# A change to a kernel

A Trainium2 kernel in Tile for eight cores. Each change is traced through the code before it is run; then its result is given, and at the end why.

## The inputs

From the reference program:

~~~python
D_MODEL = 1024
BATCH = 1
SEQ = 1024
DEPTH = 1
MIX_WIDTH = D_MODEL
POOL_WIDTH = MIX_WIDTH // 2
POOL_WINDOWS = (2, 4, 8, 16)
N_POOL_GROUPS = len(POOL_WINDOWS)
POOL_GROUP_WIDTH = POOL_WIDTH // N_POOL_GROUPS
ATTN_WIDTH = MIX_WIDTH - POOL_WIDTH
HEAD_DIM = 64
N_HEADS = ATTN_WIDTH // HEAD_DIM
IN_WIDTH = POOL_WIDTH + 3 * ATTN_WIDTH + N_HEADS
D_FF = 4 * D_MODEL
BLOCK_Q = 128
LN_EPS = 1e-5
NEG_INF = -1e30
ALPHA = float((2.0 * DEPTH) ** 0.25)
BETA = float((8.0 * DEPTH) ** -0.25)
kernel_name = "hybrid_pool_fox_postnorm_trunk"
_drawn_inputs = setup_float32
def setup_float32(seed: int = 0) -> dict:
    key = jax.random.key(0)
    ks = jax.random.split(key, 12)
    f32 = jnp.float32
    x = jax.random.normal(ks[0], (BATCH, SEQ, D_MODEL), f32)
    w_in = jax.random.normal(ks[1], (DEPTH, D_MODEL, IN_WIDTH), f32) * D_MODEL ** -0.5
    col_scale = np.ones((IN_WIDTH,), np.float32)
    col_scale[:POOL_WIDTH] = BETA
    col_scale[POOL_WIDTH + 2 * ATTN_WIDTH:POOL_WIDTH + 3 * ATTN_WIDTH] = BETA
    w_in = w_in * jnp.asarray(col_scale)
    b_f = 3.0 + 0.5 * jax.random.normal(ks[2], (DEPTH, N_HEADS), f32)
    pool_w = jax.random.normal(ks[3], (DEPTH, N_POOL_GROUPS, POOL_GROUP_WIDTH, POOL_GROUP_WIDTH), f32) * POOL_GROUP_WIDTH ** -0.5
    pool_scale = 1.0 + 0.1 * jax.random.normal(ks[4], (DEPTH, POOL_WIDTH), f32)
    w_out = jax.random.normal(ks[5], (DEPTH, MIX_WIDTH, D_MODEL), f32) * (MIX_WIDTH ** -0.5 * BETA)
    ln1_g = 1.0 + 0.05 * jax.random.normal(ks[6], (DEPTH, D_MODEL), f32)
    ln1_b = 0.02 * jax.random.normal(ks[7], (DEPTH, D_MODEL), f32)
    w_mlp1 = jax.random.normal(ks[8], (DEPTH, D_MODEL, D_FF), f32) * D_MODEL ** -0.5
    w_mlp2 = jax.random.normal(ks[9], (DEPTH, D_FF, D_MODEL), f32) * (D_FF ** -0.5 * BETA)
    ln2_g = 1.0 + 0.05 * jax.random.normal(ks[10], (DEPTH, D_MODEL), f32)
    ln2_b = 0.02 * jax.random.normal(ks[11], (DEPTH, D_MODEL), f32)
    return {"x": x, "w_in": w_in, "b_f": b_f, "pool_w": pool_w, "pool_scale": pool_scale,
            "w_out": w_out, "ln1_g": ln1_g, "ln1_b": ln1_b, "w_mlp1": w_mlp1,
            "w_mlp2": w_mlp2, "ln2_g": ln2_g, "ln2_b": ln2_b}
def setup_float32(seed=0):
    import zlib
    import numpy as np
    out = dict(_drawn_inputs(seed))
    spreads = {}
    factors = {'b_f': 32.216, 'pool_scale': 3.062, 'ln1_b': 2.752, 'ln2_b': 2.835}
    for name, (base, spread) in spreads.items():
        noise = np.random.default_rng([zlib.crc32(name.encode()), seed]).standard_normal(out[name].shape)
        drawn = base * np.exp(spread * noise) if base else spread * noise
        out[name] = __import__('jax').numpy.asarray(drawn.astype(out[name].dtype))
    for name, factor in factors.items():
        out[name] = (out[name] * factor).astype(out[name].dtype)
    return out
def setup_inputs():
    return {k: jnp.asarray(v).astype(jnp.bfloat16) for k, v in setup_float32(0).items()}
~~~

## The kernel

This version passes the check below.

~~~python
import concourse.bass as bass
import concourse.tile as tile
from concourse import mybir
ACT = mybir.ActivationFunctionType
ALU = mybir.AluOpType
AX = mybir.AxisListType
BF = mybir.dt.bfloat16
F32 = mybir.dt.float32
I32 = mybir.dt.int32
GROUP = [list(range(8))]
ALPHA = float(2.0 ** 0.25)
EPS = 1e-5
NEG = -1e30
ALL = ("core_a", "core_b", "hbm")
NC = 4
def input_shard_spec():
    return {
        "b_f": (None, ALL),
        "pool_w": (None, ("core_a", "core_b"), None, "hbm"),
        "pool_scale": (None, ALL),
        "w_out": (None, None, ALL),
        "ln1_g": (None, ALL),
        "ln1_b": (None, ALL),
        "w_mlp1": (None, None, ALL),
        "w_mlp2": (None, ALL, None),
    }
def kernel(tc, ins, outs):
    nc = tc.nc
    ds = bass.ds
    x = ins["x"][0]
    w_in, w_out = ins["w_in"][0], ins["w_out"][0]
    b_f, pool_w, pool_scale = ins["b_f"][0], ins["pool_w"][0], ins["pool_scale"][0]
    g1, b1, g2, b2 = (ins[k][0] for k in ("ln1_g", "ln1_b", "ln2_g", "ln2_b"))
    w1, w2 = ins["w_mlp1"][0], ins["w_mlp2"][0]
    out = outs[0][0]
    from contextlib import ExitStack
    es = ExitStack()
    sb = es.enter_context(tc.tile_pool(name="sb", bufs=1))
    pp = es.enter_context(tc.tile_pool(name="pp", bufs=2, space=bass.MemoryType.PSUM))
    nc.scalar.preload_act_table_set("natural_log_exp_and_others")
    ident = sb.tile([128, 128], BF, name="ident")
    nc.gpsimd.memset(ident[:], 1.0)
    nc.gpsimd.affine_select(out=ident[:], in_=ident[:], compare_op=ALU.is_equal, fill=0.0, base=0, pattern=[[-1, 128]], channel_multiplier=1)
    xs = [sb.tile([128, 1024], BF, name=f"xs{i}") for i in range(8)]
    wqk = sb.tile([128, 8, 128], BF, name="wqk")
    wvf = sb.tile([128, 8, 65], BF, name="wvf")
    wu = sb.tile([128, 8, 128], BF, name="wu")
    pw = sb.tile([128, 64], BF, name="pw")
    bf_t = sb.tile([128, 1], BF, name="bf_t")
    cols = sb.tile([128, 3], BF, name="cols")
    wo = sb.tile([128, 8, 128], BF, name="wo")
    w1s = sb.tile([128, 8, 512], BF, name="w1s")
    w2s = sb.tile([128, 4, 1024], BF, name="w2s")
    gb2 = sb.tile([4, 2, 256], BF, name="gb2")
    win_v = w_in.rearrange("(c p) n -> p c n", p=128)
    wz = sb.tile([128, 512], BF, name="wz")
    nc.vector.memset(wz[:], 0.0)
    def ldx(i):
        nc.sync.dma_start(xs[i][:], x[128 * i:128 * i + 128, :])
    ldx(0)
    nc.sync.dma_start(bf_t[:], b_f.unsqueeze(0).to_broadcast([128, 1]))
    ldx(1)
    pid = nc.sync.partition_id()
    nc.sync.dma_start(wvf[:, :, 0:64], win_v[:, :, ds(pid * 64 + 1536, 64)])
    nc.sync.dma_start(wvf[:, :, 64:65], win_v[:, :, ds(pid + 2048, 1)])
    ldx(2)
    ldx(3)
    nc.sync.dma_start(wqk[:, :, 0:64], win_v[:, :, ds(pid * 64 + 512, 64)])
    nc.sync.dma_start(wqk[:, :, 64:128], win_v[:, :, ds(pid * 64 + 1024, 64)])
    ldx(4)
    ldx(5)
    nc.sync.dma_start(wu[:], win_v[:, :, ds((pid // 2) * 128, 128)])
    nc.sync.dma_start(pw[:], pool_w[0])
    ldx(6)
    ldx(7)
    nc.sync.dma_start(cols[0:64, 0:1], pool_scale.unsqueeze(1))
    nc.sync.dma_start(cols[:, 1:2], g1.unsqueeze(1))
    nc.sync.dma_start(cols[:, 2:3], b1.unsqueeze(1))
    nc.sync.dma_start(wo[0:64], w_out[0:512, :].rearrange("(h p) n -> p h n", p=64))
    nc.sync.dma_start(wo[64:128], w_out[512:1024, :].rearrange("(h p) n -> p h n", p=64))
    nc.sync.dma_start(w1s[:], w1.rearrange("(c p) n -> p c n", p=128))
    nc.sync.dma_start(w2s[:], w2.rearrange("(c p) n -> p c n", p=128))
    nc.sync.dma_start(gb2[:, 0, :], g2.rearrange("(b c) -> b c", b=4))
    nc.sync.dma_start(gb2[:, 1, :], b2.rearrange("(b c) -> b c", b=4))
    def psT(dt=BF):
        return pp.tile([128, 1024 if dt == BF else 512], dt, name="T")
    qT = sb.tile([128, 1024], BF, name="qT")
    kT = sb.tile([128, 1024], BF, name="kT")
    R = sb.tile([128, 8, 2, 64], BF, name="R")
    U = sb.tile([128, 8, 64], BF, name="U")
    tri = sb.tile([128, 128], F32, name="tri")
    onesf = sb.tile([128, 128], F32, name="onesf")
    mask12 = sb.tile([12, 4], BF, name="mask12")
    mneg = sb.tile([128, 128], BF, name="mneg")
    mnegT = sb.tile([128, 128], BF, name="mnegT")
    D0 = sb.tile([128, 128], BF, name="D0")
    D0f = sb.tile([128, 128], BF, name="D0f")
    D1 = sb.tile([128, 128], BF, name="D1")
    colf = sb.tile([128, 3], F32, name="colf")
    ssel = sb.tile([128, 2, 2], BF, name="ssel")
    csel = sb.tile([32, 2, 128], BF, name="csel")
    grpo = sb.tile([128, 128], F32, name="grpo")
    sel4 = sb.tile([4, 32, 4], BF, name="sel4")
    eps_t = sb.tile([128, 1], F32, name="eps_t")
    vpid = nc.vector.partition_id()
    def const_a():
        nc.gpsimd.memset(tri[:], 1.0)
        nc.gpsimd.affine_select(out=tri[:], in_=tri[:], compare_op=ALU.is_ge, fill=0.0, base=0, pattern=[[1, 128]], channel_multiplier=-1)
        nc.gpsimd.memset(mneg[:], 0.0)
        nc.gpsimd.affine_select(out=mneg[:], in_=mneg[:], compare_op=ALU.is_ge, fill=NEG, base=0, pattern=[[-1, 128]], channel_multiplier=1)
        nc.gpsimd.memset(mnegT[:], 0.0)
        nc.gpsimd.affine_select(out=mnegT[:], in_=mnegT[:], compare_op=ALU.is_ge, fill=NEG, base=0, pattern=[[1, 128]], channel_multiplier=-1)
        nc.gpsimd.memset(R[:, :, 0, :], 1.0)
        nc.gpsimd.memset(onesf[:], 1.0)
        nc.gpsimd.memset(qT[64:96, :], 1.0)
        nc.gpsimd.memset(kT[64:96, :], 0.0)
        nc.gpsimd.memset(kT[96:97, :], 1.0)
        nc.vector.tensor_tensor(mask12[:], ident[0:12, 0:4], ident[0:12, 4:8], ALU.add)
        nc.vector.tensor_tensor(mask12[:], mask12[:], ident[0:12, 8:12], ALU.add)
    def const_b():
        dif_i = sb.tile([128, 128], I32, name="dif_i")
        nc.gpsimd.iota(dif_i[:], pattern=[[1, 128]], base=0, channel_multiplier=-1)
        cnt_i = sb.tile([128, 128], I32, name="cnt_i")
        nc.gpsimd.iota(cnt_i[:], pattern=[[1, 128]], base=1, channel_multiplier=0)
        wtab = sb.tile([128, 4, 3], F32, name="wtab")
        for g in range(4):
            wn = 2 << g
            nc.gpsimd.memset(wtab[:, g, 0:1], float(wn))
            nc.gpsimd.memset(wtab[:, g, 1:2], 1.0 / wn)
            nc.gpsimd.memset(wtab[:, g, 2:3], float(wn - 128))
        wsel = sb.tile([128, 3], F32, name="wsel")
        nc.vector.tensor_copy(wsel[:].unsqueeze(1), wtab[:, ds(vpid // 2, 1), :])
        dif = sb.tile([128, 128], F32, name="dif")
        nc.vector.tensor_copy(dif[:], dif_i[:])
        cnt = sb.tile([128, 128], F32, name="cnt")
        nc.vector.tensor_copy(cnt[:], cnt_i[:])
        nc.vector.tensor_scalar(cnt[:], cnt[:], wsel[:, 0:1], None, ALU.min)
        nc.vector.reciprocal(cnt[:], cnt[:])
        dt_ = sb.tile([128, 128], F32, name="dt_")
        dt2 = sb.tile([128, 128], F32, name="dt2")
        nc.vector.tensor_scalar(dt_[:], dif[:], wsel[:, 0:1], None, ALU.is_lt)
        nc.vector.scalar_tensor_tensor(dt_[:], dif[:], 0.0, dt_[:], ALU.is_ge, ALU.mult)
        nc.vector.scalar_tensor_tensor(D0[:], dt_[:], wsel[:, 1:2], ident[:], ALU.mult, ALU.subtract)
        nc.vector.tensor_tensor(dt2[:], dt_[:], cnt[:], ALU.mult)
        nc.vector.tensor_tensor(D0f[:], dt2[:], ident[:], ALU.subtract)
        nc.vector.tensor_scalar(D1[:], dif[:], wsel[:, 2:3], wsel[:, 1:2], ALU.is_lt, ALU.mult)
        nc.vector.tensor_copy(colf[0:64, 0:1], cols[0:64, 0:1])
    def const_c():
        nc.vector.tensor_copy(colf[:, 1:3], cols[:, 1:3])
        nc.gpsimd.memset(ssel[:], 0.0)
        nc.gpsimd.memset(ssel[:, 0, 0:1], 1.0)
        nc.gpsimd.memset(ssel[:, 1, 1:2], 1.0)
        nc.gpsimd.memset(csel[:], 1.0 / 1024)
        for p in range(2):
            par = ident[0:32, 0:32].rearrange("q (r p a) -> q p r a", p=2, a=2)[:, p]
            red = sb.tile([32, 1], F32, name=f"par{p}")
            nc.vector.tensor_reduce(red[:], par, AX.XY, ALU.add)
            nc.vector.tensor_scalar(csel[:, p, :], csel[:, p, :], red[:], None, ALU.mult)
        nc.gpsimd.memset(eps_t[:], EPS)
    def const_d():
        nc.gpsimd.memset(grpo[:], 0.25)
        gv = grpo[:].rearrange("p (x b) -> p x b", b=4)
        nc.gpsimd.affine_select(out=gv, in_=gv, compare_op=ALU.is_ge, fill=0.0, base=0, pattern=[[-4, 32], [0, 4]], channel_multiplier=1)
        nc.gpsimd.affine_select(out=gv, in_=gv, compare_op=ALU.is_ge, fill=0.0, base=3, pattern=[[4, 32], [0, 4]], channel_multiplier=-1)
        nc.vector.tensor_copy(sel4[:], ident[0:4, 0:4].unsqueeze(1).to_broadcast([4, 32, 4]))
    xT = sb.tile([128, 8, 1024], BF, name="xT")
    fcol = sb.tile([128, 8], F32, name="fcol")
    inc = sb.tile([128, 8], F32, name="inc")
    def tr(s):
        pT = psT()
        for c in range(8):
            nc.tensor.transpose(pT[:, 128 * c:128 * c + 128], xs[s][:, 128 * c:128 * c + 128], ident[:])
        src = pT[:].rearrange("p (c r) -> p c r", c=8)
        dst = xT[:, :, 128 * s:128 * s + 128]
        nc.vector.tensor_copy(dst[:, 0:4], src[:, 0:4])
        nc.scalar.copy(dst[:, 4:8], src[:, 4:8])
    def vf(s):
        pr = pp.tile([128, 65], F32, name="O")
        for c in range(8):
            nc.tensor.matmul(pr[:], lhsT=xT[:, c, 128 * s:128 * s + 128], rhs=wvf[:, c, :], start=(c == 0), stop=(c == 7))
        nc.vector.tensor_copy(R[:, s, 1, :], pr[:, 0:64])
        nc.vector.tensor_scalar(fcol[:, s:s + 1], pr[:, 64:65], bf_t[:], None, ALU.add)
    def qk_half(n):
        pq = pp.tile([128, 512], F32, name="M")
        cs = slice(512 * n, 512 * n + 512)
        for c in range(8):
            nc.tensor.matmul(pq[:], lhsT=wqk[:, c, :], rhs=xT[:, c, cs], start=(c == 0), stop=(c == 7))
        nc.scalar.mul(qT[0:64, cs], pq[0:64, :], 0.125)
        nc.vector.tensor_copy(kT[0:64, cs], pq[64:128, :])
    gst = {}
    def gate_a(n):
        hs = slice(4 * n, 4 * n + 4)
        f = fcol[:, hs]
        a = sb.tile([128, 4], F32, name=f"a{n}")
        nc.vector.scalar_tensor_tensor(a[:], f, -1.0, f, ALU.mult, ALU.max)
        e = sb.tile([128, 4], F32, name=f"e{n}")
        nc.scalar.activation(e[:], a[:], ACT.Exp, scale=-1.0)
        nc.scalar.activation(e[:], e[:], ACT.Ln, bias=1.0)
        ls = sb.tile([128, 4], F32, name=f"ls{n}")
        nc.vector.scalar_tensor_tensor(ls[:], f, 0.0, e[:], ALU.min, ALU.subtract)
        init = inc[:, 3:4] if n else 0.0
        nc.vector.tensor_tensor_scan(inc[:, hs], ls[:], ls[:], init, ALU.add, ALU.bypass)
        pref = sb.tile([128, 4], F32, name=f"pref{n}")
        nc.vector.tensor_tensor(pref[:], inc[:, hs], ls[:], ALU.subtract)
        gst[n] = (ls, pref)
    def gate_b(n):
        ls, pref = gst[n]
        pcf = pp.tile([128, 4], F32, name="O")
        nc.tensor.matmul(pcf[:], lhsT=tri[:], rhs=ls[:], start=True, stop=False)
        nc.tensor.matmul(pcf[:], lhsT=onesf[:], rhs=pref[:], start=False, stop=True)
        ncf = sb.tile([128, 4], F32, name=f"ncf{n}")
        nc.vector.tensor_scalar(ncf[:], pcf[:], -1.0, None, ALU.mult)
        c3 = sb.tile([128, 12], BF, name=f"c3{n}")
        r3 = sb.tile([128, 4], F32, name=f"r3{n}")
        nc.vector.tensor_copy(c3[:, 0:4], ncf[:])
        nc.vector.tensor_tensor(r3[:], ncf[:], c3[:, 0:4], ALU.subtract)
        nc.vector.tensor_copy(c3[:, 4:8], r3[:])
        nc.vector.tensor_tensor(c3[:, 8:12], r3[:], c3[:, 4:8], ALU.subtract)
        gst[n] = c3
    def gate_c(n):
        c3 = gst[n]
        pc3 = pp.tile([12, 128], BF, name="O")
        nc.tensor.transpose(pc3[:], c3[:], ident[:])
        nc.vector.tensor_tensor(
            kT[64:76, 512 * n:512 * n + 512].rearrange("p (b j) -> p b j", b=4),
            pc3[:].unsqueeze(1).to_broadcast([12, 4, 128]),
            mask12[:].unsqueeze(2).to_broadcast([12, 4, 128]),
            ALU.mult,
        )
    wuT = sb.tile([128, 1024], BF, name="wuT")
    wcu = sb.tile([128, 8, 64], BF, name="wcu")
    def pool_w_t():
        pT = psT()
        for c in range(8):
            nc.tensor.transpose(pT[:, 128 * c:128 * c + 128], wu[:, c, :], ident[:])
        nc.vector.tensor_copy(wuT[:], pT[:])
    def pool_w_m():
        pc = pp.tile([128, 8, 64], F32, name="M")
        for c in range(8):
            nc.tensor.matmul(pc[:, c, :], lhsT=wuT[:, 128 * c:128 * c + 128], rhs=pw[:], start=(c == 0), stop=(c == 7), skip_group_check=True)
        nc.scalar.copy(wcu[:], pc[:])
    def pool_proj(half):
        pu = pp.tile([128, 4, 64], F32, name="O")
        for i in range(4):
            s = 4 * half + i
            for c in range(8):
                nc.tensor.matmul(pu[:, i, :], lhsT=xT[:, c, 128 * s:128 * s + 128], rhs=wcu[:, c, :], start=(i == 0 and c == 0), stop=(i == 3 and c == 7), skip_group_check=True)
        nc.scalar.copy(U[:, 4 * half:4 * half + 4, :], pu[:])
    NSEM = 5 * NC
    mixT = [sb.tile([128, 256], BF, name=f"mixT{c}") for c in range(NC)]
    mixG = [sb.tile([128, 8, 256], BF, name=f"mixG{c}") for c in range(NC)]
    stS = [sb.tile([2, 2, 256], BF, name=f"stS{c}") for c in range(NC)]
    stG = [sb.tile([32, 256], BF, name=f"stG{c}") for c in range(NC)]
    x1S = [sb.tile([128, 256], BF, name=f"x1S{c}") for c in range(NC)]
    x1G = [sb.tile([128, 8, 256], BF, name=f"x1G{c}") for c in range(NC)]
    part = [[sb.tile([128, 1024], BF, name=f"part{c}_{j}") for j in range(2)] for c in range(NC)]
    zr = [sb.tile([128, 8, 256], BF, name=f"zr{c}") for c in range(NC)]
    oS = [sb.tile([128, 256], BF, name=f"oS{c}") for c in range(NC)]
    oG = [sb.tile([128, 8, 256], BF, name=f"oG{c}") for c in range(NC)]
    shared = mixG + stG + x1G + zr + oG
    xTs = sb.tile([128, 1024], BF, name="xTs")
    gbB = sb.tile([128, 2, 256], F32, name="gbB")
    with tc.collective(replica_groups=GROUP, shared_outs=[t[:] for t in shared], sems=NSEM) as cc:
        sems = [cc.sems[5 * c:5 * c + 5] for c in range(NC)]
        nmx, pts = {}, {}
        def s_blk(b):
            qs = slice(128 * b, 128 * b + 128)
            nk = 128 * (b + 1)
            nms = []
            for n0 in range(0, nk, 512):
                n1 = min(n0 + 512, nk)
                last = n1 == nk
                pS = pp.tile([128, 512], F32, name="S")
                nc.tensor.matmul(pS[:, 0:n1 - n0], lhsT=qT[0:76, qs], rhs=kT[0:76, n0:n1], start=True, stop=not last)
                if last:
                    nc.tensor.matmul(pS[:, nk - 128 - n0:nk - n0], lhsT=ident[:], rhs=mneg[:], start=False, stop=True)
                nm = sb.tile([128, 1], F32 if nk > 512 else BF, name=f"nm{b}_{n0}")
                nc.vector.tensor_reduce(nm[:], pS[:, 0:n1 - n0], AX.X, ALU.max, negate=True)
                nms.append(nm)
            if len(nms) == 2:
                nm = sb.tile([128, 1], BF, name=f"nmc{b}")
                nc.vector.tensor_tensor(nm[:], nms[0][:], nms[1][:], ALU.min)
            nmx[b] = nm
        def nm_row(c):
            q0 = 256 * c
            pm = pp.tile([1, 256], F32, name="O")
            for j in range(2):
                nc.tensor.matmul(pm[:, 128 * j:128 * j + 128], lhsT=nmx[2 * c + j][:], rhs=ident[:], start=(j == 0), stop=(j == 1), skip_group_check=True)
            nc.vector.tensor_copy(qT[96:97, q0:q0 + 256], pm[:])
        def st(c, k2):
            q0 = 256 * c
            nkb = 2 * c + 2
            if k2 == 0:
                pts[c] = sb.tile([128, 8, 256], BF, name="PT", bufs=2)
            PT = pts[c]
            pST = pp.tile([128, 2, 256], F32, name="S")
            for kb in (k2, k2 + 1):
                sl = slice(128 * kb, 128 * kb + 128)
                lastk = kb == nkb - 1
                qq = slice(q0 + 128, q0 + 256) if lastk else slice(q0, q0 + 256)
                dst = pST[:, 1, 0:128] if lastk else pST[:, kb - k2, :]
                nc.tensor.matmul(dst, lhsT=kT[0:97, sl], rhs=qT[0:97, qq], start=(kb == k2), stop=(kb == k2 + 1 and k2 + 2 < nkb), skip_group_check=True)
            if k2 + 2 == nkb:
                nc.tensor.matmul(pST[:, 0, 0:128], lhsT=ident[:], rhs=mnegT[:], start=False, stop=False, skip_group_check=True)
                nc.tensor.matmul(pST[:, 1, 0:128], lhsT=ident[:], rhs=mnegT[:], start=False, stop=True, skip_group_check=True)
                w = 384
            else:
                w = 512
            nc.scalar.activation(PT[:, k2:k2 + 2, :].rearrange("p a b -> p (a b)")[:, 0:w], pST[:].rearrange("p a b -> p (a b)")[:, 0:w], ACT.Exp)
        def pv(c):
            PT = pts[c]
            nkb = 2 * c + 2
            pO = pp.tile([128, 256], F32, name="O")
            for kb in range(nkb):
                lhsT = R[:, kb, :, :].rearrange("p a b -> p (a b)")
                if kb < nkb - 1:
                    nc.tensor.matmul(pO[:], lhsT=lhsT, rhs=PT[:, kb, :], start=(kb == 0), stop=False, skip_group_check=True)
                else:
                    nc.tensor.matmul(pO[:, 128:256], lhsT=lhsT, rhs=PT[:, kb, 0:128], start=False, stop=True, skip_group_check=True)
            rec = sb.tile([128, 256], F32, name="rec", bufs=2)
            nc.scalar.activation(rec[64:128, :], pO[0:64, :], ACT.Ln)
            nc.scalar.activation(rec[64:128, :], rec[64:128, :], ACT.Exp, scale=-1.0)
            nc.vector.tensor_tensor(mixT[c][64:128, :], pO[64:128, :], rec[64:128, :], ALU.mult)
        def pool_mix(c):
            pY = pp.tile([64, 256], F32, name="O")
            for j in range(2):
                b = 2 * c + j
                o_ = pY[:, 128 * j:128 * j + 128]
                nc.tensor.matmul(o_, lhsT=U[:, b, :], rhs=(D0f if b == 0 else D0)[:], start=(j == 0), stop=False, skip_group_check=True)
                if b:
                    nc.tensor.matmul(o_, lhsT=U[:, b - 1, :], rhs=D1[:], start=False, stop=(j == 1), skip_group_check=True)
            nc.vector.tensor_scalar(mixT[c][0:64, :], pY[:], colf[0:64, 0:1], None, ALU.mult)
        def send_mix(c):
            i = cc.remote_dma_broadcast_einops(mixG[c][:], mixT[c][:], remote_sem=sems[c][0], repeat="R p f -> S p R f")
            cc.wait_inc(sems[c][0], i, acquire=[mixG[c][:]])
        ys = {}
        def w_stage(c):
            pW = pp.tile([128, 256], F32, name="M")
            for h in range(8):
                nc.tensor.matmul(pW[:], lhsT=wo[:, h, :], rhs=mixG[c][:, h, :], start=(h == 0), stop=(h == 7))
            y = sb.tile([128, 256], F32, name="y", bufs=2)
            nc.vector.scalar_tensor_tensor(y[:], xTs[:, 256 * c:256 * c + 256], ALPHA, pW[:], ALU.mult, ALU.add)
            yb = sb.tile([128, 256], BF, name="yb", bufs=2)
            nc.vector.tensor_copy(yb[:], y[:])
            yq = sb.tile([128, 256], BF, name="yq", bufs=2)
            nc.scalar.activation(yq[:], y[:], ACT.Square)
            ys[c] = (y, yb, yq)
        def w_stat(c):
            y, yb, yq = ys[c]
            ps = pp.tile([2, 256], F32, name="M")
            nc.tensor.matmul(ps[:], lhsT=ssel[:, 0, :], rhs=yb[:], start=True, stop=False)
            nc.tensor.matmul(ps[:], lhsT=ssel[:, 1, :], rhs=yq[:], start=False, stop=True)
            nc.vector.tensor_copy(stS[c][:, 0, :], ps[:])
            nc.vector.tensor_tensor(stS[c][:, 1, :], ps[:], stS[c][:, 0, :], ALU.subtract)
            i = cc.remote_dma_broadcast_einops(stG[c][:], stS[c][:], remote_sem=sems[c][1], repeat="R p a f -> S (R p a) f")
            cc.wait_inc(sems[c][1], i, acquire=[stG[c][:]])
        def ln1_stage(c):
            y = ys[c][0]
            pm = pp.tile([128, 2, 256], F32, name="M")
            for k in range(2):
                nc.tensor.matmul(pm[:, k, :], lhsT=csel[:, k, :], rhs=stG[c][:], start=(k == 0), stop=(k == 1), skip_group_check=True)
            mu2 = sb.tile([128, 256], F32, name="mu2", bufs=2)
            nc.scalar.activation(mu2[:], pm[:, 0, :], ACT.Square)
            t = sb.tile([128, 256], F32, name="t", bufs=2)
            nc.vector.tensor_tensor(t[:], y[:], pm[:, 0, :], ALU.subtract)
            var = sb.tile([128, 256], F32, name="var", bufs=2)
            nc.vector.tensor_tensor(var[:], pm[:, 1, :], mu2[:], ALU.subtract)
            nc.vector.tensor_scalar(var[:], var[:], 0.0, None, ALU.max)
            nc.scalar.activation(var[:], var[:], ACT.Ln, bias=eps_t[:])
            nc.scalar.activation(var[:], var[:], ACT.Exp, scale=-0.5)
            nc.vector.tensor_tensor(t[:], t[:], var[:], ALU.mult)
            nc.vector.tensor_scalar(x1S[c][:], t[:], colf[:, 1:2], colf[:, 2:3], ALU.mult, ALU.add)
            i = cc.remote_dma_broadcast_einops(x1G[c][:], x1S[c][:], remote_sem=sems[c][2], repeat="R p f -> S p R f")
            cc.wait_inc(sems[c][2], i, acquire=[x1G[c][:]])
        xrow = {}
        def resid(c):
            pT = pp.tile([128, 2, 128], BF, name="T")
            xr = sb.tile([128, 2, 128], BF, name="xr", bufs=2)
            for j in range(2):
                nc.tensor.transpose(pT[:, j, :], x1S[c][:, 128 * j:128 * j + 128], ident[:])
            nc.scalar.mul(xr[:], pT[:], ALPHA)
            xrow[c] = xr
        hts = {}
        def mlp1(c, f2):
            if f2 == 0:
                hts[c] = sb.tile([128, 4, 256], BF, name="hT", bufs=2)
            hT = hts[c]
            pH = pp.tile([128, 2, 256], F32, name="S")
            for i in range(2):
                f = 2 * f2 + i
                for k in range(8):
                    nc.tensor.matmul(pH[:, i, :], lhsT=w1s[:, k, 128 * f:128 * f + 128], rhs=x1G[c][:, k, :], start=(i == 0 and k == 0), stop=(i == 1 and k == 7), skip_group_check=True)
            rl = sb.tile([128, 2, 256], BF, name="rl", bufs=2)
            nc.scalar.activation(rl[:], pH[:], ACT.Relu)
            nc.vector.tensor_tensor(hT[:, 2 * f2:2 * f2 + 2, :], rl[:], rl[:], ALU.mult)
        def mlp2(c, j):
            hT = hts[c]
            for n in range(2):
                pz = pp.tile([128, 512], F32, name="T")
                for f in range(4):
                    nc.tensor.matmul(pz[:], lhsT=hT[:, f, 128 * j:128 * j + 128], rhs=w2s[:, f, 512 * n:512 * n + 512], start=(f == 0), stop=(f == 3))
                if n:
                    nc.scalar.copy(part[c][j][:, 512:1024], pz[:])
                else:
                    nc.vector.tensor_copy(part[c][j][:, 0:512], pz[:])
            pd = part[c][j][:].rearrange("p (s q) -> p s q", s=8)[:, ds(vpid, 1), :]
            nc.vector.tensor_tensor(pd, pd, xrow[c][:, j:j + 1, :], ALU.add)
            rs_tot[c] = rs_tot.get(c, 0) + cc.remote_dma_broadcast_einops(
                zr[c][64 * j:64 * j + 64, :, :], part[c][j][:].rearrange("p (b q) -> p b q", b=4), remote_sem=sems[c][3],
                rearrange="R (S a) b c -> S (a b) R c")
            if j:
                cc.wait_inc(sems[c][3], rs_tot[c], acquire=[zr[c][:]])
        rs_tot = {}
        def mlp(c):
            mlp1(c, 0)
            mlp1(c, 1)
            mlp2(c, 0)
            mlp2(c, 1)
        l2 = {}
        def ln2_a(c):
            pz = pp.tile([128, 256], F32, name="O")
            for r in range(8):
                nc.tensor.matmul(pz[:], lhsT=ident[:], rhs=zr[c][:, r, :], start=(r == 0), stop=(r == 7))
            st = sb.tile([128, 6], F32, name="st", bufs=2)
            nc.vector.bn_stats(st[:], pz[:])
            mv = sb.tile([128, 2], F32, name="mv", bufs=2)
            l2[c] = (pz, mv)
            nc.vector.bn_aggr(mv[:], st[:])
            nc.vector.scalar_tensor_tensor(mv[:, 1:2], mv[:, 0:1], mv[:, 0:1], mv[:, 1:2], ALU.mult, ALU.add)
        def ln2_b(c):
            pz, mv = l2[c]
            pg = pp.tile([128, 2], F32, name="O")
            nc.tensor.matmul(pg[:], lhsT=grpo[:], rhs=mv[:], start=True, stop=True)
            mg = sb.tile([128, 2], F32, name="mg", bufs=2)
            nc.vector.tensor_copy(mg[:], pg[:])
            m2 = sb.tile([128, 1], F32, name="m2", bufs=2)
            nc.vector.tensor_tensor(m2[:], mg[:, 0:1], mg[:, 0:1], ALU.mult)
            nc.vector.tensor_scalar(m2[:], mg[:, 1:2], m2[:], 0.0, ALU.subtract, ALU.max)
            nc.scalar.activation(m2[:], m2[:], ACT.Ln, bias=eps_t[:])
            nc.scalar.activation(m2[:], m2[:], ACT.Exp, scale=-0.5)
            o1 = sb.tile([128, 256], F32, name="o1", bufs=2)
            nc.vector.scalar_tensor_tensor(o1[:], pz[:], mg[:, 0:1], gbB[:, 0, :], ALU.subtract, ALU.mult)
            nc.vector.scalar_tensor_tensor(oS[c][:], o1[:], m2[:], gbB[:, 1, :], ALU.mult, ALU.add)
            i = cc.remote_dma_broadcast_einops(oG[c][:], oS[c][:], remote_sem=sems[c][4], repeat="R p f -> S p R f")
            cc.wait_inc(sems[c][4], i, acquire=[oG[c][:]])
            for j in range(2):
                r0 = 256 * c + 128 * j
                dst = out[r0:r0 + 128, :].rearrange("(S a) (b q) -> (a b) S q", S=8, b=4)
                (nc.sync if j else nc.scalar).dma_start(dst, oG[c][64 * j:64 * j + 64, :, :])
        es2 = ExitStack()
        es2.enter_context(tc.manual_schedule(engines={mybir.EngineType.PE}))
        pw0 = pp.tile([128, 512], F32, name="S")
        for i in range(5):
            nc.tensor.matmul(pw0[:], lhsT=wz[:, 0:128], rhs=wz[:], start=(i == 0), stop=(i == 4))
        tr(0)
        tr(1)
        vf(0)
        vf(1)
        tr(2)
        vf(2)
        tr(3)
        vf(3)
        const_a()
        gate_a(0)
        qk_half(0)
        tr(4)
        gate_b(0)
        vf(4)
        tr(5)
        vf(5)
        gate_c(0)
        s_blk(0)
        s_blk(1)
        pool_w_t()
        s_blk(2)
        s_blk(3)
        nm_row(0)
        tr(6)
        st(0, 0)
        nm_row(1)
        pool_w_m()
        vf(6)
        st(1, 0)
        st(1, 2)
        tr(7)
        pv(0)
        pool_proj(0)
        const_b()
        pv(1)
        vf(7)
        pool_mix(0)
        send_mix(0)
        gate_a(1)
        qk_half(1)
        nc.vector.tensor_copy(xTs[:].unsqueeze(1), xT[:, ds(vpid, 1), :])
        pool_mix(1)
        send_mix(1)
        gate_b(1)
        pool_proj(1)
        const_c()
        gate_c(1)
        s_blk(4)
        s_blk(5)
        w_stage(0)
        nm_row(2)
        s_blk(6)
        w_stat(0)
        s_blk(7)
        st(2, 0)
        w_stage(1)
        st(2, 2)
        nm_row(3)
        st(2, 4)
        ln1_stage(0)
        w_stat(1)
        st(3, 0)
        pv(2)
        pool_mix(2)
        send_mix(2)
        st(3, 2)
        st(3, 4)
        st(3, 6)
        ln1_stage(1)
        pv(3)
        pool_mix(3)
        send_mix(3)
        resid(0)
        w_stage(2)
        const_d()
        mlp1(0, 0)
        w_stat(2)
        w_stage(3)
        mlp1(0, 1)
        w_stat(3)
        ln1_stage(2)
        resid(1)
        mlp2(0, 0)
        ln1_stage(3)
        mlp2(0, 1)
        pgb = pp.tile([128, 2, 256], F32, name="M")
        nc.tensor.matmul(pgb[:].rearrange("p a b -> p (a b)"), lhsT=sel4[:].rearrange("p a b -> p (a b)"), rhs=gb2[:].rearrange("p a b -> p (a b)"), start=True, stop=True)
        nc.scalar.copy(gbB[:], pgb[:])
        mlp1(1, 0)
        mlp1(1, 1)
        resid(2)
        resid(3)
        mlp2(1, 0)
        ln2_a(0)
        mlp2(1, 1)
        ln2_b(0)
        mlp1(2, 0)
        mlp1(2, 1)
        ln2_a(1)
        mlp2(2, 0)
        ln2_b(1)
        mlp2(2, 1)
        mlp1(3, 0)
        mlp1(3, 1)
        ln2_a(2)
        mlp2(3, 0)
        ln2_b(2)
        mlp2(3, 1)
        ln2_a(3)
        ln2_b(3)
        es2.close()
    es.close()
~~~

## The check

Each version is built for the chip and then run in the instruction-level simulator with its race detector on. The run must end, and the outputs must be finite and agree with the reference within bounds. A version can fail by a data race, a semaphore race, a deadlock, NaN or inf, wrong values, a read of memory that it has not written, or a refusal by the build. The simulator fills memory that was never written with NaN and refuses most reads of bytes that still belong to an earlier tile. Tile gives a tile its slot at its first write; tiles of one tag take their slots in the order in which the code first writes them, while other ready work may be reordered; a deadlock over slots is found when the kernel is built. The race detector takes semaphore waits and drains, with what follows from them, as order. Queue order serves between TensorE's matmuls and transposes, except in the row-tile case below; on another engine it does not order a compute instruction's write after an earlier compute instruction's read, whatever the distance. It also counts as data races, when nothing orders them, two engines on one PSUM bank and 32-partition quadrant, reads included; two matmuls from different row tiles of one tiling mode into one bank and quadrant; and two Pool instructions in which different Q7 cores both read or both write the same 16 partitions, the cores being counted from each operand's start partition. A wait on an engine's compute instruction covers its earlier compute instructions. Most reads of SBUF or PSUM bytes last written under another tensor's name are refused, padding included.

## Change 1, to the kernel above

~~~diff
--- before.py
+++ after.py
@@ -53,6 +53,7 @@
     w2s = sb.tile([128, 4, 1024], BF, name="w2s")
     gb2 = sb.tile([4, 2, 256], BF, name="gb2")
     win_v = w_in.rearrange("(c p) n -> p c n", p=128)
+    vpid = nc.vector.partition_id()
     wz = sb.tile([128, 512], BF, name="wz")
     nc.vector.memset(wz[:], 0.0)
     def ldx(i):
@@ -69,10 +70,10 @@
     nc.sync.dma_start(wqk[:, :, 64:128], win_v[:, :, ds(pid * 64 + 1024, 64)])
     ldx(4)
     ldx(5)
+    ldx(6)
+    ldx(7)
     nc.sync.dma_start(wu[:], win_v[:, :, ds((pid // 2) * 128, 128)])
     nc.sync.dma_start(pw[:], pool_w[0])
-    ldx(6)
-    ldx(7)
     nc.sync.dma_start(cols[0:64, 0:1], pool_scale.unsqueeze(1))
     nc.sync.dma_start(cols[:, 1:2], g1.unsqueeze(1))
     nc.sync.dma_start(cols[:, 2:3], b1.unsqueeze(1))
@@ -102,67 +103,66 @@
     grpo = sb.tile([128, 128], F32, name="grpo")
     sel4 = sb.tile([4, 32, 4], BF, name="sel4")
     eps_t = sb.tile([128, 1], F32, name="eps_t")
-    vpid = nc.vector.partition_id()
-    def const_a():
-        nc.gpsimd.memset(tri[:], 1.0)
-        nc.gpsimd.affine_select(out=tri[:], in_=tri[:], compare_op=ALU.is_ge, fill=0.0, base=0, pattern=[[1, 128]], channel_multiplier=-1)
-        nc.gpsimd.memset(mneg[:], 0.0)
-        nc.gpsimd.affine_select(out=mneg[:], in_=mneg[:], compare_op=ALU.is_ge, fill=NEG, base=0, pattern=[[-1, 128]], channel_multiplier=1)
-        nc.gpsimd.memset(mnegT[:], 0.0)
-        nc.gpsimd.affine_select(out=mnegT[:], in_=mnegT[:], compare_op=ALU.is_ge, fill=NEG, base=0, pattern=[[1, 128]], channel_multiplier=-1)
-        nc.gpsimd.memset(R[:, :, 0, :], 1.0)
-        nc.gpsimd.memset(onesf[:], 1.0)
-        nc.gpsimd.memset(qT[64:96, :], 1.0)
-        nc.gpsimd.memset(kT[64:96, :], 0.0)
-        nc.gpsimd.memset(kT[96:97, :], 1.0)
-        nc.vector.tensor_tensor(mask12[:], ident[0:12, 0:4], ident[0:12, 4:8], ALU.add)
-        nc.vector.tensor_tensor(mask12[:], mask12[:], ident[0:12, 8:12], ALU.add)
+    g_ = nc.gpsimd
+    dif_i = sb.tile([128, 128], I32, name="dif_i")
+    g_.iota(dif_i[:], pattern=[[1, 128]], base=0, channel_multiplier=-1)
+    cnt_i = sb.tile([128, 128], I32, name="cnt_i")
+    g_.iota(cnt_i[:], pattern=[[1, 128]], base=1, channel_multiplier=0)
+    wtab = sb.tile([128, 4, 3], F32, name="wtab")
+    for g in range(4):
+        wn = 2 << g
+        g_.memset(wtab[:, g, 0:1], float(wn))
+        g_.memset(wtab[:, g, 1:2], 1.0 / wn)
+        g_.memset(wtab[:, g, 2:3], float(wn - 128))
+    g_.memset(R[:, :, 0, :], 1.0)
+    g_.memset(tri[:], 1.0)
+    g_.affine_select(out=tri[:], in_=tri[:], compare_op=ALU.is_ge, fill=0.0, base=0, pattern=[[1, 128]], channel_multiplier=-1)
+    g_.memset(onesf[:], 1.0)
+    g_.memset(kT[64:96, :], 0.0)
+    g_.memset(kT[96:97, :], 1.0)
+    g_.memset(qT[64:96, :], 1.0)
+    g_.memset(mneg[:], 0.0)
+    g_.affine_select(out=mneg[:], in_=mneg[:], compare_op=ALU.is_ge, fill=NEG, base=0, pattern=[[-1, 128]], channel_multiplier=1)
+    g_.memset(mnegT[:], 0.0)
+    g_.affine_select(out=mnegT[:], in_=mnegT[:], compare_op=ALU.is_ge, fill=NEG, base=0, pattern=[[1, 128]], channel_multiplier=-1)
+    g_.memset(ssel[:], 0.0)
+    g_.memset(ssel[:, 0, 0:1], 1.0)
+    g_.memset(ssel[:, 1, 1:2], 1.0)
+    g_.memset(csel[:], 1.0 / 1024)
+    g_.memset(eps_t[:], EPS)
+    g_.memset(grpo[:], 0.25)
+    gv = grpo[:].rearrange("p (x b) -> p x b", b=4)
+    g_.affine_select(out=gv, in_=gv, compare_op=ALU.is_ge, fill=0.0, base=0, pattern=[[-4, 32], [0, 4]], channel_multiplier=1)
+    g_.affine_select(out=gv, in_=gv, compare_op=ALU.is_ge, fill=0.0, base=3, pattern=[[4, 32], [0, 4]], channel_multiplier=-1)
+    nc.vector.tensor_tensor(mask12[:], ident[0:12, 0:4], ident[0:12, 4:8], ALU.add)
+    nc.vector.tensor_tensor(mask12[:], mask12[:], ident[0:12, 8:12], ALU.add)
+    nc.vector.tensor_copy(sel4[:], ident[0:4, 0:4].unsqueeze(1).to_broadcast([4, 32, 4]))
+    dif = sb.tile([128, 128], F32, name="dif")
+    nc.vector.tensor_copy(dif[:], dif_i[:])
+    cnt = sb.tile([128, 128], F32, name="cnt")
+    nc.vector.tensor_copy(cnt[:], cnt_i[:])
+    wsel = sb.tile([128, 3], F32, name="wsel")
+    dt_ = sb.tile([128, 128], F32, name="dt_")
+    dt2 = sb.tile([128, 128], F32, name="dt2")
     def const_b():
-        dif_i = sb.tile([128, 128], I32, name="dif_i")
-        nc.gpsimd.iota(dif_i[:], pattern=[[1, 128]], base=0, channel_multiplier=-1)
-        cnt_i = sb.tile([128, 128], I32, name="cnt_i")
-        nc.gpsimd.iota(cnt_i[:], pattern=[[1, 128]], base=1, channel_multiplier=0)
-        wtab = sb.tile([128, 4, 3], F32, name="wtab")
-        for g in range(4):
-            wn = 2 << g
-            nc.gpsimd.memset(wtab[:, g, 0:1], float(wn))
-            nc.gpsimd.memset(wtab[:, g, 1:2], 1.0 / wn)
-            nc.gpsimd.memset(wtab[:, g, 2:3], float(wn - 128))
-        wsel = sb.tile([128, 3], F32, name="wsel")
         nc.vector.tensor_copy(wsel[:].unsqueeze(1), wtab[:, ds(vpid // 2, 1), :])
-        dif = sb.tile([128, 128], F32, name="dif")
-        nc.vector.tensor_copy(dif[:], dif_i[:])
-        cnt = sb.tile([128, 128], F32, name="cnt")
-        nc.vector.tensor_copy(cnt[:], cnt_i[:])
         nc.vector.tensor_scalar(cnt[:], cnt[:], wsel[:, 0:1], None, ALU.min)
-        nc.vector.reciprocal(cnt[:], cnt[:])
-        dt_ = sb.tile([128, 128], F32, name="dt_")
-        dt2 = sb.tile([128, 128], F32, name="dt2")
         nc.vector.tensor_scalar(dt_[:], dif[:], wsel[:, 0:1], None, ALU.is_lt)
         nc.vector.scalar_tensor_tensor(dt_[:], dif[:], 0.0, dt_[:], ALU.is_ge, ALU.mult)
         nc.vector.scalar_tensor_tensor(D0[:], dt_[:], wsel[:, 1:2], ident[:], ALU.mult, ALU.subtract)
+        nc.vector.tensor_scalar(D1[:], dif[:], wsel[:, 2:3], wsel[:, 1:2], ALU.is_lt, ALU.mult)
+    def const_b2():
+        nc.vector.reciprocal(cnt[:], cnt[:])
         nc.vector.tensor_tensor(dt2[:], dt_[:], cnt[:], ALU.mult)
         nc.vector.tensor_tensor(D0f[:], dt2[:], ident[:], ALU.subtract)
-        nc.vector.tensor_scalar(D1[:], dif[:], wsel[:, 2:3], wsel[:, 1:2], ALU.is_lt, ALU.mult)
+    def const_c():
         nc.vector.tensor_copy(colf[0:64, 0:1], cols[0:64, 0:1])
-    def const_c():
         nc.vector.tensor_copy(colf[:, 1:3], cols[:, 1:3])
-        nc.gpsimd.memset(ssel[:], 0.0)
-        nc.gpsimd.memset(ssel[:, 0, 0:1], 1.0)
-        nc.gpsimd.memset(ssel[:, 1, 1:2], 1.0)
-        nc.gpsimd.memset(csel[:], 1.0 / 1024)
         for p in range(2):
             par = ident[0:32, 0:32].rearrange("q (r p a) -> q p r a", p=2, a=2)[:, p]
             red = sb.tile([32, 1], F32, name=f"par{p}")
             nc.vector.tensor_reduce(red[:], par, AX.XY, ALU.add)
             nc.vector.tensor_scalar(csel[:, p, :], csel[:, p, :], red[:], None, ALU.mult)
-        nc.gpsimd.memset(eps_t[:], EPS)
-    def const_d():
-        nc.gpsimd.memset(grpo[:], 0.25)
-        gv = grpo[:].rearrange("p (x b) -> p x b", b=4)
-        nc.gpsimd.affine_select(out=gv, in_=gv, compare_op=ALU.is_ge, fill=0.0, base=0, pattern=[[-4, 32], [0, 4]], channel_multiplier=1)
-        nc.gpsimd.affine_select(out=gv, in_=gv, compare_op=ALU.is_ge, fill=0.0, base=3, pattern=[[4, 32], [0, 4]], channel_multiplier=-1)
-        nc.vector.tensor_copy(sel4[:], ident[0:4, 0:4].unsqueeze(1).to_broadcast([4, 32, 4]))
     xT = sb.tile([128, 8, 1024], BF, name="xT")
     fcol = sb.tile([128, 8], F32, name="fcol")
     inc = sb.tile([128, 8], F32, name="inc")
@@ -180,11 +180,16 @@
             nc.tensor.matmul(pr[:], lhsT=xT[:, c, 128 * s:128 * s + 128], rhs=wvf[:, c, :], start=(c == 0), stop=(c == 7))
         nc.vector.tensor_copy(R[:, s, 1, :], pr[:, 0:64])
         nc.vector.tensor_scalar(fcol[:, s:s + 1], pr[:, 64:65], bf_t[:], None, ALU.add)
-    def qk_half(n):
-        pq = pp.tile([128, 512], F32, name="M")
+    pqs = {}
+    def qk_half(n, part):
         cs = slice(512 * n, 512 * n + 512)
-        for c in range(8):
+        if part == 0:
+            pqs[n] = pp.tile([128, 512], F32, name="M")
+        pq = pqs[n]
+        for c in range(4 * part, 4 * part + 4):
             nc.tensor.matmul(pq[:], lhsT=wqk[:, c, :], rhs=xT[:, c, cs], start=(c == 0), stop=(c == 7))
+        if part == 0:
+            return
         nc.scalar.mul(qT[0:64, cs], pq[0:64, :], 0.125)
         nc.vector.tensor_copy(kT[0:64, cs], pq[64:128, :])
     gst = {}
@@ -196,6 +201,11 @@
         e = sb.tile([128, 4], F32, name=f"e{n}")
         nc.scalar.activation(e[:], a[:], ACT.Exp, scale=-1.0)
         nc.scalar.activation(e[:], e[:], ACT.Ln, bias=1.0)
+        gst[n] = e
+    def gate_a2(n):
+        hs = slice(4 * n, 4 * n + 4)
+        f = fcol[:, hs]
+        e = gst[n]
         ls = sb.tile([128, 4], F32, name=f"ls{n}")
         nc.vector.scalar_tensor_tensor(ls[:], f, 0.0, e[:], ALU.min, ALU.subtract)
         init = inc[:, 3:4] if n else 0.0
@@ -320,6 +330,10 @@
             rec = sb.tile([128, 256], F32, name="rec", bufs=2)
             nc.scalar.activation(rec[64:128, :], pO[0:64, :], ACT.Ln)
             nc.scalar.activation(rec[64:128, :], rec[64:128, :], ACT.Exp, scale=-1.0)
+            pos[c] = (pO, rec)
+        pos = {}
+        def pv2(c):
+            pO, rec = pos[c]
             nc.vector.tensor_tensor(mixT[c][64:128, :], pO[64:128, :], rec[64:128, :], ALU.mult)
         def pool_mix(c):
             pY = pp.tile([64, 256], F32, name="O")
@@ -368,6 +382,10 @@
             nc.vector.tensor_scalar(var[:], var[:], 0.0, None, ALU.max)
             nc.scalar.activation(var[:], var[:], ACT.Ln, bias=eps_t[:])
             nc.scalar.activation(var[:], var[:], ACT.Exp, scale=-0.5)
+            l1[c] = (t, var)
+        l1 = {}
+        def ln1_b(c):
+            t, var = l1[c]
             nc.vector.tensor_tensor(t[:], t[:], var[:], ALU.mult)
             nc.vector.tensor_scalar(x1S[c][:], t[:], colf[:, 1:2], colf[:, 2:3], ALU.mult, ALU.add)
             i = cc.remote_dma_broadcast_einops(x1G[c][:], x1S[c][:], remote_sem=sems[c][2], repeat="R p f -> S p R f")
@@ -392,6 +410,10 @@
                     nc.tensor.matmul(pH[:, i, :], lhsT=w1s[:, k, 128 * f:128 * f + 128], rhs=x1G[c][:, k, :], start=(i == 0 and k == 0), stop=(i == 1 and k == 7), skip_group_check=True)
             rl = sb.tile([128, 2, 256], BF, name="rl", bufs=2)
             nc.scalar.activation(rl[:], pH[:], ACT.Relu)
+            rls[c, f2] = rl
+        rls = {}
+        def sq(c, f2):
+            rl, hT = rls[c, f2], hts[c]
             nc.vector.tensor_tensor(hT[:, 2 * f2:2 * f2 + 2, :], rl[:], rl[:], ALU.mult)
         def mlp2(c, j):
             hT = hts[c]
@@ -440,6 +462,9 @@
             nc.scalar.activation(m2[:], m2[:], ACT.Exp, scale=-0.5)
             o1 = sb.tile([128, 256], F32, name="o1", bufs=2)
             nc.vector.scalar_tensor_tensor(o1[:], pz[:], mg[:, 0:1], gbB[:, 0, :], ALU.subtract, ALU.mult)
+            l2[c] = (o1, m2)
+        def ln2_c(c):
+            o1, m2 = l2[c]
             nc.vector.scalar_tensor_tensor(oS[c][:], o1[:], m2[:], gbB[:, 1, :], ALU.mult, ALU.add)
             i = cc.remote_dma_broadcast_einops(oG[c][:], oS[c][:], remote_sem=sems[c][4], repeat="R p f -> S p R f")
             cc.wait_inc(sems[c][4], i, acquire=[oG[c][:]])
@@ -448,119 +473,143 @@
                 dst = out[r0:r0 + 128, :].rearrange("(S a) (b q) -> (a b) S q", S=8, b=4)
                 (nc.sync if j else nc.scalar).dma_start(dst, oG[c][64 * j:64 * j + 64, :, :])
         es2 = ExitStack()
-        es2.enter_context(tc.manual_schedule(engines={mybir.EngineType.PE}))
+        E = mybir.EngineType
+        es2.enter_context(tc.manual_schedule(engines={E.PE, E.DVE, E.Activation, E.Pool}))
         pw0 = pp.tile([128, 512], F32, name="S")
-        for i in range(5):
-            nc.tensor.matmul(pw0[:], lhsT=wz[:, 0:128], rhs=wz[:], start=(i == 0), stop=(i == 4))
+        for i in range(7):
+            nc.tensor.matmul(pw0[:], lhsT=wz[:, 0:128], rhs=wz[:], start=(i == 0), stop=(i == 6))
         tr(0)
         tr(1)
         vf(0)
         vf(1)
+        const_b()
         tr(2)
         vf(2)
         tr(3)
         vf(3)
-        const_a()
         gate_a(0)
-        qk_half(0)
+        qk_half(0, 0)
+        gate_a2(0)
+        gate_b(0)
+        qk_half(0, 1)
         tr(4)
-        gate_b(0)
+        gate_c(0)
+        tr(5)
         vf(4)
-        tr(5)
-        vf(5)
-        gate_c(0)
         s_blk(0)
         s_blk(1)
-        pool_w_t()
+        vf(5)
         s_blk(2)
         s_blk(3)
+        tr(6)
         nm_row(0)
-        tr(6)
+        vf(6)
+        tr(7)
+        nm_row(1)
         st(0, 0)
-        nm_row(1)
+        vf(7)
+        gate_a(1)
+        st(1, 0)
+        qk_half(1, 0)
+        st(1, 2)
+        gate_a2(1)
+        pool_w_t()
+        pv(0)
+        gate_b(1)
         pool_w_m()
-        vf(6)
-        st(1, 0)
-        st(1, 2)
-        tr(7)
-        pv(0)
+        qk_half(1, 1)
+        const_b2()
+        gate_c(1)
+        pv2(0)
         pool_proj(0)
-        const_b()
+        const_c()
         pv(1)
-        vf(7)
         pool_mix(0)
         send_mix(0)
-        gate_a(1)
-        qk_half(1)
-        nc.vector.tensor_copy(xTs[:].unsqueeze(1), xT[:, ds(vpid, 1), :])
+        s_blk(4)
+        s_blk(5)
+        pv2(1)
         pool_mix(1)
         send_mix(1)
-        gate_b(1)
+        nm_row(2)
+        nc.vector.tensor_copy(xTs[:].unsqueeze(1), xT[:, ds(vpid, 1), :])
         pool_proj(1)
-        const_c()
-        gate_c(1)
-        s_blk(4)
-        s_blk(5)
+        s_blk(6)
         w_stage(0)
-        nm_row(2)
-        s_blk(6)
-        w_stat(0)
         s_blk(7)
         st(2, 0)
-        w_stage(1)
+        w_stat(0)
         st(2, 2)
         nm_row(3)
+        w_stage(1)
         st(2, 4)
-        ln1_stage(0)
         w_stat(1)
         st(3, 0)
         pv(2)
+        st(3, 2)
+        st(3, 4)
+        ln1_stage(0)
+        pv2(2)
         pool_mix(2)
         send_mix(2)
-        st(3, 2)
-        st(3, 4)
         st(3, 6)
-        ln1_stage(1)
         pv(3)
+        ln1_b(0)
+        pv2(3)
         pool_mix(3)
         send_mix(3)
+        ln1_stage(1)
+        w_stage(2)
+        ln1_b(1)
         resid(0)
-        w_stage(2)
-        const_d()
+        w_stat(2)
+        resid(1)
         mlp1(0, 0)
-        w_stat(2)
         w_stage(3)
+        sq(0, 0)
         mlp1(0, 1)
         w_stat(3)
         ln1_stage(2)
-        resid(1)
+        sq(0, 1)
+        ln1_b(2)
         mlp2(0, 0)
         ln1_stage(3)
+        ln1_b(3)
         mlp2(0, 1)
         pgb = pp.tile([128, 2, 256], F32, name="M")
         nc.tensor.matmul(pgb[:].rearrange("p a b -> p (a b)"), lhsT=sel4[:].rearrange("p a b -> p (a b)"), rhs=gb2[:].rearrange("p a b -> p (a b)"), start=True, stop=True)
         nc.scalar.copy(gbB[:], pgb[:])
         mlp1(1, 0)
-        mlp1(1, 1)
+        sq(1, 0)
         resid(2)
         resid(3)
+        mlp1(1, 1)
+        sq(1, 1)
+        ln2_a(0)
         mlp2(1, 0)
-        ln2_a(0)
+        ln2_b(0)
+        ln2_c(0)
         mlp2(1, 1)
-        ln2_b(0)
         mlp1(2, 0)
+        sq(2, 0)
         mlp1(2, 1)
+        sq(2, 1)
         ln2_a(1)
         mlp2(2, 0)
         ln2_b(1)
+        ln2_c(1)
         mlp2(2, 1)
         mlp1(3, 0)
+        sq(3, 0)
         mlp1(3, 1)
+        sq(3, 1)
         ln2_a(2)
         mlp2(3, 0)
         ln2_b(2)
+        ln2_c(2)
         mlp2(3, 1)
         ln2_a(3)
         ln2_b(3)
+        ln2_c(3)
         es2.close()
     es.close()
~~~

### Trace

1. The diff, hunk by hunk.
 - `vpid` moves ahead of `wz`; its readers are `const_b`, the `xTs` copy and `mlp2`.
 - `ldx(6)` and `ldx(7)` move ahead of the `wu` and `pw` loads on the sync queue.
 - The constants become top-level Pool code (`g_`): `dif_i`, `cnt_i`, `wtab`, `R[:, :, 0, :]`, `tri`, `onesf`, `kT[64:97]`, `qT[64:96]`, `mneg`, `mnegT`, `ssel`, `csel`, `eps_t`, `grpo`. `const_b` is split into `const_b` and `const_b2`; `const_c` takes the `colf` copies; `const_d` goes.
 - `qk_half(n, part)` splits one accumulation over a PSUM tile of tag "M".
 - `gate_a` splits into `gate_a` and `gate_a2`, with `gst[n]` carrying `e`.
 - `pv` splits off `pv2`, which holds `pO` (tag "O") and `rec`.
 - `ln1_stage` splits off `ln1_b` (`t`, `var`); `mlp1` splits off `sq` (`rl`); `ln2_b` splits off `ln2_c` (`o1`, `m2`).
 - The schedule: `manual_schedule` goes from `{PE}` to `{E.PE, E.DVE, E.Activation, E.Pool}`, seven warm-up matmuls replace five, and the calls are reordered.

2. Loads and `vpid`. `xs[6]`, `xs[7]`, `wu` and `pw` keep separate tiles and their own writers; `wu` is first read in `pool_w_t`, later in the code. `vpid` is computed before any `ds(vpid, ...)`. Closed by those lines.

3. Constants: does each have its bytes before its first read? `dif_i` is written by `g_.iota` before `nc.vector.tensor_copy(dif[:], dif_i[:])`, and `wtab` by twelve memsets before `wsel` reads it in `const_b`. `csel` is memset whole, then multiplied by `red` in `const_c`, which is called before `ln1_stage(0)`. `colf[0:64, 0:1]` is written in `const_c`, called just before `pool_mix(0)`. `D0f` comes from `const_b2`, also before `pool_mix(0)`, and `D0` and `D1` from `const_b`. `cnt` gets its `min` in `const_b` and its `reciprocal` in `const_b2`, in that order. `kT[64:76]` is memset before `gate_c` overwrites it. All have writers under the same names, and Tile tracks these dependencies.

4. `qk_half`. Part 0 runs `range(0, 4)` with start at c = 0; part 1 runs `range(4, 8)` with stop at c = 7. For n = 1, `pool_w_m` takes a second "M" tile between the parts. Does its `start=True` clear the other group's bits? Two live tiles lie in different banks, and by the Trainium skill's PSUM page `first_mm` clears only its own bank. It closes. "M" has two slots; `pc` is freed by `scalar.copy(wcu...)`, which for its data waits only on `pool_w_m`.

5. Tag "O" around `pv(0)`. `pO(0)` stays live until `pv2(0)`. In between, `gate_b(1)` takes `pcf`, released by the `ncf` read, and `gate_c(1)` takes `pc3`. With two slots, `pc3` can use the one that `pcf` gave back, provided a slot comes from a free pool and not by strict rotation. The kernel before the change bears this out: there `resid(2)` and `resid(3)` fill both "T" slots ahead of the four `pz` tiles of `mlp2(1, ·)`, and it passes. `pv(1)` with `pool_mix(0)` is two live tiles; `pv(2)` with `pool_mix(2)` after `pv2(2)` fits also.

6. SBUF tags with two buffers. `rec`: `pv2(c)` precedes `pv(c + 2)`. `t`, `var`: `ln1_b(0)` precedes `ln1_stage(1)`. `y`: `w_stage(2)` comes after `ln1_stage(0)` has read `ys[0]`, and `w_stage(3)` after `ln1_stage(1)`. `rl`: `sq(c, f2)` follows each `mlp1` before two more are made. `hT`: `hts[2]` is first written at `sq(2, 0)`, after both `mlp2(0, ·)`. No cycle in these.

7. Tag "xr" in `resid`: `xr = sb.tile([128, 2, 128], BF, name="xr", bufs=2)`, whose only writer is `nc.scalar.mul(xr[:], pT[:], ALPHA)` on ScalarE. Its readers are the adds in `mlp2`: `nc.vector.tensor_tensor(pd, pd, xrow[c][:, j:j + 1, :], ALU.add)` for j = 0 and 1.
 - `resid(0)` takes slot A and `resid(1)` slot B.
 - `resid(2)` needs A, free after the add of `mlp2(0, 1)`, which is earlier in the code.
 - `resid(3)` needs B, free only after the adds of both `mlp2(1, 0)` and `mlp2(1, 1)`, which are later in the code.

 The new order reads: `mlp1(1, 0)`, `sq(1, 0)`, `resid(2)`, `resid(3)`, `mlp1(1, 1)`, `sq(1, 1)`, `ln2_a(0)`, `mlp2(1, 0)`, ..., `mlp2(1, 1)`.

8. Can ScalarE pass over `resid(3)`'s multiply? Formerly only PE was in `manual_schedule`, so that multiply could be put after the later ScalarE work while its `pT` waited in one "T" slot. Now `E.Activation` is in the set, and ScalarE keeps code order; the Trainium skill also gives that engine a strict FIFO. Behind the multiply on ScalarE come:
 - `nc.scalar.activation(rl[:], pH[:], ACT.Relu)` of `mlp1(1, 1)`;
 - `nc.scalar.copy(part[c][j][:, 512:1024], pz[:])` of `mlp2(1, 0)` and of `mlp2(1, 1)`.

 The chain: the multiply of `resid(3)` waits for slot B; slot B waits for the adds of `mlp2(1, ·)`; the add of `mlp2(1, 0)` needs `part[1][0]`, made from `pz`, whose matmuls read all four f of `hT`; `hT[:, 2:4]` is written by `sq(1, 1)` from the `rl` of the Relu; that Relu stands behind the multiply. The cycle is closed.

9. Is there another free xr slot? At `resid(3)` A holds `xrow[2]`, read only by `mlp2(2, ·)`, and B holds `xrow[1]`. `bufs=2` leaves no third. The first write of the tile is the multiply itself, so the late binding of the slot does not help; it is the very instruction that stalls. No semaphore or DMA timing enters the chain, so it holds on every schedule that keeps the stated order.

10. Remaining places, briefly. `ln2_b` then `ln2_c`: `l2[c]` is rebound after `pz` was read, and `gbB` is written before `ln2_b(0)`. `pos`, `l1` and `rls` are all assigned before their first use. New operands keep the engines and memories of the old code; Pool touches no PSUM.

11. Weighing. Data order, PSUM banks and operand legality showed no fault. The certain one is the slot cycle on "xr": four-engine code order puts the ScalarE multiply of `resid(3)` ahead of the Relu and copies on which its slot's release depends. The forecast is a deadlock over slots, found when the kernel is built.

Verdict before the run: it deadlocks (chance of passing: 4 in 100).

### Result

The version deadlocked.

~~~text
concourse.bass_interp.DeadlockException: Deadlock detected!
Tile xr_1101 (needed by I-1104, InstActivation from kernel.py::399) is waiting for a slot of tag 'xr' (without tag= or offset=, a tile's tag is its name) of pool 'sb' (bufs=2); all of that tag's slots are held by xr_1096, xr_943.
If the tiles on a line above must be live at the same time, raise bufs= for their tag or give some of them another tag.
Core 0, ins I-1123, InstActivation from kernel.py::412 deadlocked waiting for instruction I-1104, InstActivation from kernel.py::399 to start in instruction I-1123
Core 0, ins I-1124, InstTensorTensor from kernel.py::417 deadlocked waiting for instruction I-1123, InstActivation from kernel.py::412 to complete in instruction I-1124
Core 0, ins I-1135, InstBNStats from kernel.py::447 deadlocked waiting for instruction I-1124, InstTensorTensor from kernel.py::417 to start in instruction I-1135
Core 0, ins I-1137, InstBNStatsAggregate from kernel.py::450 deadlocked waiting for instruction I-1135, InstBNStats from kernel.py::447 to complete in instruction I-1137
Core 0, ins I-1138, InstTensorScalarPtr from kernel.py::451 deadlocked waiting for instruction I-1137, InstBNStatsAggregate from kernel.py::450 to complete in instruction I-1138
Core 0, ins I-1142, InstMatmult from kernel.py::423 deadlocked waiting for instruction I-1124, InstTensorTensor from kernel.py::417 to complete in instruction I-1142
Core 0, ins I-1143, InstMatmult from kernel.py::423 deadlocked waiting for instruction I-1124, InstTensorTensor from kernel.py::417 to complete in instruction I-1143
Core 0, ins I-1143, InstMatmult from kernel.py::423 deadlocked waiting for instruction I-1142, InstMatmult from kernel.py::423 to start in instruction I-1143
Core 0, ins I-1144, InstTensorCopy from kernel.py::427 deadlocked waiting for instruction I-1143, InstMatmult from kernel.py::423 to complete in instruction I-1144
Core 0, ins I-1144, InstTensorCopy from kernel.py::4
~~~

## Trying a fix

Steps 7 to 9 found this fault. The waiting xr_1101 is the tile of resid(3), written by I-1104; xr_1096 and xr_943 belong to resid(2) and resid(1). I-1123 is the Relu of mlp1(1, 1), I-1124 its square. The message is cut after I-1144.

~~~diff
--- before.py
+++ after.py
@@ -583,5 +583,4 @@
         sq(1, 0)
         resid(2)
-        resid(3)
         mlp1(1, 1)
         sq(1, 1)
@@ -591,4 +590,5 @@
         ln2_c(0)
         mlp2(1, 1)
+        resid(3)
         mlp1(2, 0)
         sq(2, 0)
~~~

With resid(3) after mlp2(1, 1), both adds that read xrow[1] precede its multiply, so one of the two xr slots can be freed; its first reader, in mlp2(3, 0), is still later. The T tile is read at once, and no memory is added. A recount of tags O, M, S, T, hT, rl, t, var, y, o1 and PT finds every needed release earlier in code. The remaining risk is a race or ordering fault hidden by the deadlock. Chance of passing: 88 in 100.

The patched version passed the check.

The run confirms that moving `resid(3)` behind `mlp2(1, 1)` ends the deadlock and that no second fault hid behind it for the check; the patched version was not run on a chip. The patch cures the fault at its source. All four engines stay in `manual_schedule`. It gives up only the early place of `resid(3)` beside `resid(2)`: its transposes can no longer be issued ahead of the work of `mlp2(1, ·)`. Its multiply could not have run before the adds of `mlp2(1, ·)` in any case, since one of the two slots is free only after them.

## Why change 1 failed

Under `manual_schedule` an engine keeps code order, so an instruction that waits for a slot must not stand ahead of work on which that slot's last readers depend. The rule follows from that order and from Tile binding a slot at the first write. Before the change only PE was held to code order, so ScalarE could run the copies of `mlp2(1, ·)` before the multiply of `resid(3)`.

On a chip. The build stops while the instructions are being ordered, so no program exists and nothing reaches a chip.

The trace in hindsight. Steps 7 and 8 decided it, and step 9 closed the way out. Step 6 holds: `hts[2]` is first written at `sq(2, 0)`, after both `mlp2(0, ·)`, and each `mlp1` is followed by its `sq` before the next `mlp1`. Step 5 rested on an inference, that a slot comes from a free pool; its support was the comparison with the earlier kernel that the step itself makes. The patched version leaves the order around tags "O" and "M" in steps 4 and 5 untouched, and it passed.

To carry over. When a change adds an engine to `manual_schedule`, check each tile: at least one slot of its tag must become free without its first write or, where that write is on an engine in the set, anything behind it on that engine, and the chain to the slot's last readers is to be followed through data and through the code order of every engine in the set.
